# A change to a kernel

A Trainium2 kernel in raw Bass. Each change is traced through the code before it is run; then its result is given, and at the end why.

## The inputs

From the reference program:

~~~python
D_MODEL = 1024
BATCH = 1
SEQ = 256
DEPTH = 2
N_MIXERS = 2
N_A = (DEPTH + 1) // 2
N_B = DEPTH // 2
SSM_EXPAND = 2
D_INNER = SSM_EXPAND * D_MODEL
SSM_HEAD_DIM = 64
SSM_HEADS = D_INNER // SSM_HEAD_DIM
SSM_GROUPS = 8
SSM_HPG = SSM_HEADS // SSM_GROUPS
SSM_STATE = 128
CONV_K = 4
CONV_DIM = D_INNER + 2 * SSM_GROUPS * SSM_STATE
SSM_IN_DIM = D_INNER + CONV_DIM + SSM_HEADS
NORM_GROUP = D_INNER // SSM_GROUPS
CHUNK = 128
DT_MIN = 0.001
DT_MAX = 0.1
MLA_HEADS = 16
Q_LORA = 384
KV_LORA = 256
QK_NOPE = 64
QK_ROPE = 32
V_DIM = 64
QK_DIM = QK_NOPE + QK_ROPE
MLA_IN_DIM = Q_LORA + KV_LORA + QK_ROPE
ROPE_THETA = 10000.0
Q_BLOCK = 128
D_FF = 2816
EPS = 1e-6
DEPTH_2 = 1
CHUNK_2 = 64
MLSTM_HEADS = 4
MLSTM_HD = D_MODEL // MLSTM_HEADS
MLSTM_W = MLSTM_HEADS * MLSTM_HD
DIFF_HEADS = 8
DIFF_HD = D_MODEL // (2 * DIFF_HEADS)
DIFF_W = DIFF_HEADS * 2 * DIFF_HD
RET_HEADS = 4
RET_HD = D_MODEL // RET_HEADS
RET_W = RET_HEADS * RET_HD
N_IN = sum(IN_SIZES)
def setup_inputs(seed=0):
    out = dict(first_inputs(seed))
    for name, value in second_inputs(seed + 1).items():
        if name != "x":
            out[name + "_2"] = value
    return out
def setup_inputs(seed=0):
    import zlib
    import numpy as np
    out = dict(_drawn_inputs(seed))
    spreads = {}
    factors = {'mla_q_a_norm': 6.337,
     'mla_q_norm': 6.525,
     'mla_k_norm': 6.452,
     'diff_lambda_2': 5.429,
     'diff_subln_2': 2.903}
    for name, (base, spread) in spreads.items():
        noise = np.random.default_rng([zlib.crc32(name.encode()), seed]).standard_normal(out[name].shape)
        drawn = base * np.exp(spread * noise) if base else spread * noise
        out[name] = __import__('jax').numpy.asarray(drawn.astype(out[name].dtype))
    for name, factor in factors.items():
        out[name] = (out[name] * factor).astype(out[name].dtype)
    return out
~~~

## The kernel

This version passes the check below. Parts that the changes do not touch are left out, as marked.

~~~python
import math
from contextlib import ExitStack
import numpy as np
import concourse.bass as bass
from concourse import mybir
FP32 = mybir.dt.float32
FP32R = mybir.dt.float32r
I32 = mybir.dt.int32
ALU = mybir.AluOpType
ACT = mybir.ActivationFunctionType
AX = mybir.AxisListType
P = 128
SEQ = 256
NT = SEQ // P
DM = 1024
KD = DM // P
EPS = 1e-6
FF = 2816
FCH = 256
NFF = FF // FCH
SLOTS = 3
BLK = 2048
BIG = 1e30
D_INNER, SSM_HEADS, SSM_P, SSM_N, SSM_G = 2048, 32, 64, 128, 8
SSM_R = SSM_HEADS // SSM_G
XBC = D_INNER + 2 * SSM_G * SSM_N
CONV_K = 4
# ... lines 28 to 33 left out
LH, LD = 4, 256
LDV = LD + 1
DH, DHD = 8, 64
# ... lines 37 to 43 left out
LAM_INIT = 0.8 - 0.6 * math.exp(-0.3 * 0)
TRI = 3 * P
class Block:
    def __init__(self, size, loads):
        self.size, self.loads = size, loads
# ... lines 49 to 71 left out
    def link(self, ins):
        self.mark(ins)
        self.wait()
def build(nc, x, positions, norm_w, ffn_w_gate, ffn_w_up, ffn_w_down, ssm_w_in, ssm_conv_w,
# ... lines 76 to 80 left out
    with ctx:
        ctx.enter_context(nc.allow_non_contiguous_dma(reason="small tables and narrow columns"))
        def sb(name, shape, dt=FP32, where=ctx):
            return where.enter_context(nc.sbuf_tensor(name, shape, dt))
        def sem(name):
            return ctx.enter_context(nc.semaphore(name))
        def sems(prefix, names):
            return {n: sem(f"{prefix}_{n}") for n in names.split()}
        blocks = []
# ... lines 90 to 105 left out
        def natural_blocks(w, c0, chunks, width=512):
# ... lines 107 to 126 left out
        N = {}
# ... lines 128 to 173 left out
        whi = [sb(f"whi{s}", [P, BLK], FP32R) for s in range(SLOTS)]
        wlo = [sb(f"wlo{s}", [P, BLK], FP32R) for s in range(SLOTS)]
        raw_loaded = [sem(f"raw_loaded{s}") for s in range(SLOTS)]
        hi_done, lo_done, block_used = sem("hi_done"), sem("lo_done"), sem("block_used")
        xs_ = sb("x_sb", [P, NT, DM])
        xn = sb("xn", [P, NT, DM])
        XTh = sb("XTh", [P, KD, SEQ], FP32R)
# ... lines 181 to 186 stand in the diff
        cols = [sb(f"cols{i}", [P, P]) for i in range(3)]
        s_x, s_rows, s_rowt, s_rowc, s_const, s_out, s_gain = (
# ... lines 189 to 198 left out
        PS = ctx.enter_context(nc.psum_tensor("PS", [P, 8, 512], FP32))
        psD = PS[:, 0:4, :]
        psG = PS[:, 4:6, :]
        psT = PS[:, 6, :]
        psS = PS[:, 7, :]
# ... lines 204 to 206 left out
        ff_s = sb("ff_s", [P, NT, FCH])
        ff_a = sb("ff_a", [P, NT, FCH])
        aTh = sb("aTh", [P, 2 * SEQ], FP32R)
        aTl = sb("aTl", [P, 2 * SEQ], FP32R)
        stat = sb("stat", [P, NT])
        var = sb("var", [P, NT])
# ... lines 213 to 235 left out
        def wait_block(pe, n, it=0):
            pe.wait_ge(lo_done, n + 1 + SLOTS * it)
# ... lines 238 to 241 left out
        def mul_rows(pe, n, it, k0, nk, width, banks, first, last, Xh=XTh, Xl=XTl, ready=None):
            s = n % SLOTS
            wait_block(pe, n, it)
            for k in range(nk):
                if ready is not None:
                    pe.wait_ge(*ready(k0 + k))
                sl = slice(k * width, (k + 1) * width)
                for t in range(NT):
                    ts_ = slice(t * P, (t + 1) * P)
                    m = mm3(pe, banks[t], Xh[:, k0 + k, ts_], Xl[:, k0 + k, ts_], whi[s][:, sl], wlo[s][:, sl],
                            first and k == 0, last and k == nk - 1)
            m.then_inc(block_used, 1)
            return m
# ... lines 255 to 268 left out
        def mul_features(pe, n, bank):
            s = n % SLOTS
            wait_block(pe, n)
            for c in range(2):
                for k in range(KD):
                    sl = slice(k * 2 * P + c * P, k * 2 * P + (c + 1) * P)
                    o = bank[:, c * SEQ:(c + 1) * SEQ]
                    pe.matmul(o, whi[s][:, sl], XTh[:, k, :], start=(k == 0), stop=False)
                    pe.matmul(o, whi[s][:, sl], XTl[:, k, :], start=False, stop=False)
                    m = pe.matmul(o, wlo[s][:, sl], XTh[:, k, :], start=False, stop=(k == KD - 1))
            m.then_inc(block_used, 1)
            return m
        def mul_first_features(pe, n, norm):
            s = n % SLOTS
            wait_block(pe, n)
            for k in range(KD):
                pe.wait_ge(*normed(norm, k))
# ... lines 286 to 291 stand in the diff
            m.then_inc(block_used, 1)
        def features(i):
# ... lines 294 to 360 left out
        def hi_upto(act, at, n):
            while at.n <= min(n, NB - 1):
                split_hi(act, at.n)
                at.n += 1
        def lo_upto(dve, at, n):
            while at.n <= min(n, NB - 1):
                split_lo(dve, at.n)
                at.n += 1
# ... lines 369 to 381 left out
        def norm_act(act, i, col):
            S = S_N
# ... lines 384 to 394 left out
        def norm_dve(dve, i, col, update=None):
            S = S_N
# ... lines 397 to 417 left out
        def norm_pool(pool, i):
            S = S_N
# ... lines 420 to 423 left out
        def norm_pe(pe, i):
            S = S_N
# ... lines 426 to 475 left out
        psum_ = sb("prob_sum", [P, NT, MH])
        rsum = sb("rsum", [P, NT, MH])
# ... lines 478 to 485 stand in the diff
        expa = sb("expa", [SSM_HEADS, 1], where=ssm_ctx)
        dskip = sb("dskip", [P, SSM_HEADS], where=ssm_ctx)
        hcol = sb("hcol", [P, 2, NT, SSM_HEADS], where=ssm_ctx)
        xs_t = sb("xs_t", [P, 3, 2, SEQ], where=ssm_ctx)
        zs = sb("zs", [P, NT, D_INNER], where=ssm_ctx)
        decay = sb("decay", [P, SSM_R * TRI], where=ssm_ctx)
        mix = sb("mix", [P, SSM_R * TRI], where=ssm_ctx)
        cb = sb("cb", [P, TRI], where=ssm_ctx)
        dxs = sb("dxs", [P, 2, NT, SSM_R * SSM_P], where=ssm_ctx)
        gss = sb("gss", [P, SSM_G, NT], where=ssm_ctx)
        gvar = sb("gvar", [P, SSM_G, NT], where=ssm_ctx)
        grstd = sb("grstd", [P, SSM_G, NT], where=ssm_ctx)
        sq_junk = ff_s
        with ExitStack() as sub:
            BC = sb("BC", [P, 2 * SSM_G, SEQ], where=sub)
            xs_nat = sb("xs_nat", [P, NT, D_INNER], where=sub)
        with ExitStack() as sub:
# ... lines 503 to 509 stand in the diff
        def xbc_tiles(i):
# ... lines 511 to 529 stand in the diff
                            c = (kind * NT + t) * SSM_HEADS
                            m = pe.transpose(psS[:, c:c + SSM_HEADS], hrow[:, row, t * P:(t + 1) * P],
                                             ident[0:SSM_HEADS, 0:SSM_HEADS])
                    m.then_inc(A["dtN"], 1)
                b = i - 10
                if b >= 0:
                    pe.wait_ge(A["silu"], 8 + b + 1)
                    if b >= 2:
                        pe.wait_ge(A["nat"], b - 1)
                    for t in range(NT):
                        for c in range(2):
# ... lines 541 to 566 stand in the diff
            def outputs(g):
# ... lines 568 to 593 stand in the diff
                pe.wait_ge(A["gs"], g + 1)
                if g >= 2:
# ... lines 596 to 610 left out
        def conv_act(act, S, i, n, tiles, taps, bias, dst, prev):
            if n is not None:
                act.wait_ge(block_used, n + 1)
                if i >= 2:
                    act.wait_ge(S["silu"], i - 1)
                for c in range(2):
                    m = act.activation(conv_acc[:, i % 2, c, :], features(i)[:, c, :], ACT.Identity,
                                       scale=taps(tiles[c], CONV_K - 1), bias=bias(tiles[c]))
                m.then_inc(S["acc"], 1)
            if prev is not None:
                act.wait_ge(S["tap"], i)
                act.activation(prev, conv_acc[:, (i - 1) % 2, :, :], ACT.Silu).then_inc(S["silu"], 1)
        def conv_dve(dve, own, S, i, tiles, taps):
            dve.wait_ge(S["acc"], i + 1)
            for j in range(CONV_K - 2, -1, -1):
# ... lines 626 to 632 left out
                else:
                    m.then_inc(S["tap"], 1)
        def ssm_taps(ct, j):
            return cols[1][:, j * (XBC // P) + ct:j * (XBC // P) + ct + 1]
# ... lines 637 to 653 stand in the diff
                    prev = xs_t[:, (i - 9) % 3, :, :]
                    if i - 9 >= 3:
                        act.wait_ge(A["turned"], i - 9 - 2)
# ... lines 657 to 660 left out
            for b in range(6, 8):
                ssm_nat(act, b)
# ... lines 663 to 670 stand in the diff
                        act.activation(sq_junk[:, t, :], zs[:, t, g * 256:(g + 1) * 256], ACT.Square,
                                       accum_out=gss[:, g, t:t + 1]).then_inc(A["sq"], 1)
                k = g + 2
                if k < 8 and k % 2:
                    act.wait_ge(block_used, nz + k + 1)
                    q = k // 2
                    act.activation(zs[:, :, q * 512:(q + 1) * 512], psD[:, (2 * q) % 4:(2 * q) % 4 + 2, :], ACT.Silu)\
                       .then_inc(A["z"], 1)
            for g in range(SSM_G):
                hi_upto(act, at, no + g + 1)
                act.wait_ge(A["gt"], g + 1)
                for c in range(2):
                    k = 2 * g + c
                    act.activation(gTh[:, k, :], psG[:, g % 2, c * SEQ:(c + 1) * SEQ], ACT.Copy,
                                   scale=cols[0][:, 112 + k:113 + k]).then_inc(A["gh"], 1)
            hi_upto(act, at, no + 9)
        def ssm_nat(act, b):
            act.wait_ge(A["turned"], b + 1)
            act.activation(xs_nat[:, :, b * 256:(b + 1) * 256],
                           psG[:, b % 2, :].rearrange("p (t n) -> p t n", t=NT), ACT.Copy).then_inc(A["nat"], 1)
        def ssm_dve(dve, at, own):
# ... lines 692 to 761 stand in the diff
                    m.then_inc(A["gs"], 1)
            for g in range(SSM_G):
                lo_upto(dve, at, no + g + 1)
                dve.wait_ge(A["gh"], 2 * g + 2)
                for c in range(2):
                    k = 2 * g + c
                    m = dve.scalar_tensor_tensor(out=gTl[:, k, :], in0=psG[:, g % 2, c * SEQ:(c + 1) * SEQ],
                                                 scalar=cols[0][:, 112 + k:113 + k], in1=gTh[:, k, :].bitcast(FP32),
                                                 op0=ALU.mult, op1=ALU.subtract)
# ... lines 771 to 794 stand in the diff
        v_nat = sb("v_nat", [P, NT, MH, DV], where=mla_ctx)
# ... lines 796 to 811 left out
        RW = KVL + DR
# ... lines 813 to 1006 left out
            dve.tensor_scalar(hvar[:, 2, :], hss[:, 2, :], 1.0 / DR, EPS, ALU.mult, ALU.add).then_inc(M["var"], 1)
# ... lines 1008 to 1071 left out
        b2 = ExitStack()
        QK = sb("QK", [P, 2 * KD, SEQ], where=b2)
# ... lines 1074 to 1079 left out
        lam_row = sb("lam_row", [P, 4, DHD], where=b2)
        sub_row = sb("sub_row", [P, 2 * DHD], where=b2)
        gbias = sb("gbias", [LH, 2], where=b2)
        lcol = sb("lcol", [P, 2, NT, LH], where=b2)
        lsum = sb("lsum", [P, 2], where=b2)
# ... lines 1085 to 1092 left out
        with ExitStack() as sub:
            gate_w = sb("gate_w", [P, TRI], where=sub)
            W = sb("W", [P, TRI], where=sub)
# ... lines 1096 to 1099 left out
            AW = sb("AW", [P, TRI], where=sub)
            AWT = sb("AWT", [P, TRI], where=sub)
# ... lines 1102 to 1108 stand in the diff
            mul_rows(pe, n, 0, 0, 4, 512, banks, True, False)
            mul_rows(pe, n + 1, 0, 4, 4, 512, banks, False, True)
# ... lines 1111 to 1122 left out
        def values_T(pe, h, width):
            v = V[:, :, h * width:(h + 1) * width]
            pe.matmul(PS[:, 6, 0:width], W[:, 0:P], v[:, 0, :], start=True, stop=True)
            pe.matmul(PS[:, 7, 0:width], W[:, P:2 * P], v[:, 0, :], start=True, stop=False)
            return pe.matmul(PS[:, 7, 0:width], W[:, 2 * P:TRI], v[:, 1, :], start=False, stop=True)
# ... lines 1128 to 1147 stand in the diff
                        for t in range(NT):
                            c = (k * NT + t) * LH
                            m = pe.transpose(psS[:, c:c + LH], grow[:, r, t * P:(t + 1) * P], ident[0:LH, 0:LH])
                    m.then_inc(B["gcolt"], 1)
            for c in range(2):
                pe.wait_ge(B["tap"], 6 + 2 * c)
                chunk(pe, N["mv"] + 2 * c, c)
            pe.wait_ge(B["silu"], 8)
            pe.wait_ge(B["gcol"], 1)
# ... lines 1157 to 1255 left out
        def squares_act(act, at, i, width, banks):
            act.wait_ge(B["o"], i + 1)
            for t in range(NT):
                act.activation(ff_s[:, t, 0:width], banks[t], ACT.Square, accum_out=oss[:, i, t:t + 1]).then_inc(B["sq"], 1)
        def features_act(act, at, n):
            for i in range(8):
                hi_upto(act, at, n + i + 2)
                act.wait_ge(block_used, n + i + 1)
                act.activation(QK[:, 2 * i:2 * i + 2, :], PS[:, i % 4, :].rearrange("p (c n) -> p c n", c=2), ACT.Copy)\
# ... lines 1265 to 1286 stand in the diff
                hi_upto(act, at, N["mo"] + h + 2)
                act.wait_ge(B["seg"], h + 1)
                act.activation(gate_w[:, :], gate_w[:, :], ACT.Exp, scale=-1.0).then_inc(B["w"], 1)
# ... lines 1290 to 1298 left out
            for h in range(DH + 1):
                hi_upto(act, at, N["gd"] + h // 2 + 2)
                if h < DH:
                    act.wait_ge(B["nm"], h + 1)
                    for t, sl in enumerate((slice(0, P), slice(P, TRI))):
                        for c in range(2):
                            act.activation(U[:, h % 2, c, sl], U[:, h % 2, c, sl], ACT.Exp, scale=DHD ** -0.5,
                                           bias=dnm[:, h % 2, t, c:c + 1],
# ... lines 1307 to 1362 left out
        def head_norm_dve(dve, own, i, width, eps_scale=None):
            dve.wait_ge(B["sq"], NT * (i + 1))
            if eps_scale is None:
                dve.tensor_scalar(ovar[:, i, :], oss[:, i, :], 1.0 / width, EPS, ALU.mult, ALU.add).then_inc(B["var"], 1)
            else:
                own.link(dve.tensor_tensor(ovar[:, i, :], oss[:, i, :], eps_scale, ALU.mult))
                own.link(dve.tensor_tensor(ovar[:, i, :], ovar[:, i, :], eps_scale, ALU.mult))
                dve.tensor_scalar(ovar[:, i, :], ovar[:, i, :], 1.0 / width, EPS, ALU.mult, ALU.add).then_inc(B["var"], 1)
            dve.wait_ge(B["r"], i + 1)
        def gate_out_dve(dve, first):
            for c in range(2):
                dve.wait_ge(B["gev"], first + c)
                dve.tensor_tensor(xn[:, :, c * 512:(c + 1) * 512], xn[:, :, c * 512:(c + 1) * 512],
                                  GT[:, :, c * 512:(c + 1) * 512], ALU.mult).then_inc(B["hs"], 1)
        def b2_dve(dve, at, own):
            lo_upto(dve, at, N["if"] + 2)
# ... lines 1379 to 1421 stand in the diff
                lo_upto(dve, at, N["mo"] + h + 1)
                dve.wait_ge(B["s"], h + 1)
                if h:
                    dve.wait_ge(B["W"], h)
# ... lines 1426 to 1428 left out
                m.then_inc(B["seg"], 1)
# ... lines 1430 to 1520 left out
                dve.tensor_tensor(W[:, :], psG[:, 0, 0:TRI], rdec[:, h, :], ALU.mult).then_inc(B["W"], 1)
# ... lines 1522 to 1539 left out
            dve.tensor_tensor(Y[:, :, :], Y[:, :, :], GT[:, :, :], ALU.add).then_inc(B["yv"], 1)
# ... lines 1541 to 1543 left out
                pool.tensor_tensor(gate_w[:, :], gate_w[:, :], causal[:, :], ALU.mult).then_inc(B["wm"], 1)
# ... lines 1545 to 1670 left out
            post_act(act, 1, 7, NB)
        @block.vector
# ... lines 1673 to 1678 stand in the diff
            norm_dve(dve, 0, 0)
            ffn_dve(dve, 0, at, own)
# ... lines 1681 to 1739 left out
~~~

## The check

Each version is built for the chip and then run in the instruction-level simulator with its race detector on. The run must end, and the outputs must be finite and agree with the reference within bounds. A version can fail by a data race, a semaphore race, a deadlock, NaN or inf, wrong values, a read of memory that it has not written, or a refusal by the build. The simulator fills memory that was never written with NaN and refuses most reads of bytes that still belong to an earlier tile.

## Change 1, to the kernel above

~~~diff
--- before.py
+++ after.py
@@ -181,6 +181,7 @@
         XTl = sb("XTl", [P, KD, SEQ], FP32R)
         ident = sb("ident", [P, P])
         causal = sb("causal", [P, TRI])
+        ident_r = sb("ident_r", [SSM_HEADS, SSM_HEADS], FP32R)
         neghalf = sb("neghalf", [P, 16])
         ones = sb("ones", [P, SEQ])
         rows = [sb(f"rows{i}", [P, P]) for i in range(3)]
@@ -286,6 +287,16 @@
                 for c in range(2):
                     sl = slice(k * 2 * P + c * P, k * 2 * P + (c + 1) * P)
                     o = psG[:, c, 0:SEQ]
+                    pe.matmul(o, whi[s][:, sl], XTh[:, k, :], start=(k == 0), stop=False)
+                    pe.matmul(o, whi[s][:, sl], XTl[:, k, :], start=False, stop=False)
+                    m = pe.matmul(o, wlo[s][:, sl], XTh[:, k, :], start=False, stop=(k == KD - 1))
+            m.then_inc(block_used, 1)
+        def mul_narrow(pe, n, parts):
+            s, size = n % SLOTS, blocks[n].size // KD
+            wait_block(pe, n)
+            for o, c0, width in parts:
+                for k in range(KD):
+                    sl = slice(k * size + c0, k * size + c0 + width)
                     pe.matmul(o, whi[s][:, sl], XTh[:, k, :], start=(k == 0), stop=False)
                     pe.matmul(o, whi[s][:, sl], XTl[:, k, :], start=False, stop=False)
                     m = pe.matmul(o, wlo[s][:, sl], XTh[:, k, :], start=False, stop=(k == KD - 1))
@@ -478,8 +489,8 @@
         notyet = sb("notyet", [P, TRI])
         ssm_ctx = ExitStack()
         conv_acc = sb("conv_acc", [P, 2, 2, SEQ])
-        dt_nat = ff_a[:, :, 0:SSM_HEADS]
         hrow = sb("hrow", [SSM_HEADS, 8, SEQ], where=ssm_ctx)
+        acs_hi, acs_lo = aTh[0:SSM_HEADS, 0:SEQ], aTl[0:SSM_HEADS, 0:SEQ]
         H_X, H_E, H_LN, H_D, H_Q, H_DT, H_DA, H_ACS = range(8)
         dtb = sb("dtb", [SSM_HEADS, 1], where=ssm_ctx)
         alog = sb("alog", [SSM_HEADS, 1], where=ssm_ctx)
@@ -503,7 +514,7 @@
             gTh = sb("gTh", [P, D_INNER // P, SEQ], FP32R, where=sub)
             gTl = sb("gTl", [P, D_INNER // P, SEQ], FP32R, where=sub)
         ssm_ctx.close()
-        A = sems("ssm", "in dtn dtt xb e dta dtN coln acc tap silu turned nat z b seg cbm e_done m dx y yz sq var r gs "
+        A = sems("ssm", "in xb e dta dtN coln acc tap silu turned nat z b cbm e_done m dx y y_read yz sq var r gs "
                         "gt gh gl")
         NXB = 16
         HALF = SSM_R * SEQ
@@ -511,19 +522,24 @@
             return (16 + 2 * i, 17 + 2 * i) if i < 8 else (2 * (i - 8), 2 * (i - 8) + 1)
         def ssm_pe(pe):
             nd, nx, nz, no = N["dt"], N["bc"], N["z"], N["ssm_out"]
+            def z_block(k):
+                q, h = k // 2, k % 2
+                if h == 0:
+                    if q < 2:
+                        pe.wait_ge(A["tap"], 14 + 2 * q)
+                    else:
+                        pe.wait_ge(A["z"], q - 1)
+                mul_rows(pe, nz + k, 0, 4 * h, 4, 512, [psD[:, (2 * q) % 4 + t, :] for t in range(NT)], h == 0, h == 1)
             mul_first_features(pe, N["bc0"], 1)
-            mul_rows(pe, nd, 0, 0, KD, SSM_HEADS, [psT[:, 0:SSM_HEADS], psS[:, 0:SSM_HEADS]], True, True)
-            mul_features(pe, nx + 1, psD[:, 1, :])
-            pe.wait_ge(A["dtn"], 1)
-            for t in range(NT):
-                m = pe.transpose(psT[0:SSM_HEADS, t * P:(t + 1) * P], dt_nat[:, t, :], ident[:, :])
-            m.then_inc(A["dtt"], 1)
+            mul_narrow(pe, nd, [(psT[0:SSM_HEADS, 0:SEQ], 0, SSM_HEADS)])
             for i in range(NXB + 2):
-                if 2 <= i < NXB:
+                if i == NXB:
+                    z_block(0)
+                if 1 <= i < NXB:
                     if i >= 4:
                         pe.wait_ge(A["tap"], i - 3)
                     mul_features(pe, nx + i, psD[:, i % 4, :])
-                if i == 4:
+                if i == 6:
                     pe.wait_ge(A["dta"], 1)
                     for kind, row in enumerate((H_DT, H_ACS)):
                         for t in range(NT):
@@ -541,26 +557,19 @@
                             m = pe.transpose(psG[:, b % 2, t * SEQ + c * P:t * SEQ + (c + 1) * P],
                                              xs_t[:, b % 3, c, t * P:(t + 1) * P], ident[:, :])
                     m.then_inc(A["turned"], 1)
-            def z_block(k):
-                q, h = k // 2, k % 2
-                if h == 0:
-                    if q < 2:
-                        pe.wait_ge(A["tap"], 14 + 2 * q)
-                    else:
-                        pe.wait_ge(A["z"], q - 1)
-                mul_rows(pe, nz + k, 0, 4 * h, 4, 512, [psD[:, (2 * q) % 4 + t, :] for t in range(NT)], h == 0, h == 1)
             def scores(g):
                 if g == 0:
                     pe.wait_ge(A["coln"], 1)
                     pe.wait_ge(A["nat"], 8)
                 else:
-                    pe.wait_ge(A["seg"], g)
+                    pe.wait_ge(A["e_done"], g)
                     pe.wait_ge(A["cbm"], g)
                 for r in range(SSM_R):
                     h = g * SSM_R + r
-                    pe.matmul(psG[:, r // 2, (r % 2) * SEQ:(r % 2 + 1) * SEQ],
-                              ident[0:SSM_HEADS, h:h + 1].to_broadcast([SSM_HEADS, P]), hrow[:, H_ACS, :],
-                              start=True, stop=True)
+                    one = ident_r[:, h:h + 1].to_broadcast([SSM_HEADS, P])
+                    o = psG[:, r // 2, (r % 2) * SEQ:(r % 2 + 1) * SEQ]
+                    pe.matmul(o, one, acs_hi[:, :], start=True, stop=False)
+                    pe.matmul(o, one, acs_lo[:, :], start=False, stop=True)
                 pe.matmul(psT[:, 0:SEQ], BC[:, g, 0:P], BC[:, SSM_G + g, :], start=True, stop=True)
                 pe.matmul(psT[:, SEQ:TRI], BC[:, g, P:SEQ], BC[:, SSM_G + g, P:SEQ], start=True, stop=True)\
                   .then_inc(A["b"], 1)
@@ -568,26 +577,24 @@
                 pe.wait_ge(A["m"], g + 1)
                 pe.wait_ge(A["dx"], g + 1)
                 if g >= 1:
-                    pe.wait_ge(A["yz"], g)
+                    pe.wait_ge(A["y_read"], g)
                 W = SSM_R * SSM_P
                 for t in range(NT):
-                    pe.matmul(psS[:, t * W:(t + 1) * W], ident[:, :], dxs[:, g % 2, t, :], start=True, stop=False)
                     for r in range(SSM_R):
                         o = psS[:, t * W + r * SSM_P:t * W + (r + 1) * SSM_P]
                         hc = slice((g * SSM_R + r) * SSM_P, (g * SSM_R + r + 1) * SSM_P)
                         m = pe.matmul(o, mix[:, r * SEQ + t * P:r * SEQ + (t + 1) * P], xs_nat[:, 0, hc],
-                                      start=False, stop=(t == 0 and r == 3))
+                                      start=True, stop=(t == 0))
                         if t == 1:
                             m = pe.matmul(o, mix[:, HALF + r * P:HALF + (r + 1) * P], xs_nat[:, 1, hc],
-                                          start=False, stop=(r == 3))
+                                          start=False, stop=True)
                 m.then_inc(A["y"], 1)
             scores(0)
-            z_block(0)
             z_block(1)
             for g in range(SSM_G):
-                outputs(g)
                 if g + 1 < SSM_G:
                     scores(g + 1)
+                outputs(g)
                 if g + 2 < 8:
                     z_block(g + 2)
             def turn(g):
@@ -637,17 +644,17 @@
         def ssm_act(act, at, own):
             nd, nx, nz, no = N["dt"], N["bc"], N["z"], N["ssm_out"]
             hi_upto(act, at, nd + 2)
-            act.wait_ge(block_used, nd + 1)
-            act.activation(dt_nat, PS[:, 6:8, 0:SSM_HEADS], ACT.Copy).then_inc(A["dtn"], 1)
-            hi_upto(act, at, nd + 3)
             act.wait_ge(A["in"], 48)
             act.activation(expa[:, :], alog[:, :], ACT.Exp).then_inc(A["e"], 1)
-            act.wait_ge(A["xb"], 1)
-            act.activation(hrow[:, H_E, :], hrow[:, H_Q, :], ACT.Exp, scale=-1.0).then_inc(A["e"], 1)
-            act.wait_ge(A["e"], 2)
-            act.activation(hrow[:, H_LN, :], hrow[:, H_E, :], ACT.Ln, bias=ones[0:SSM_HEADS, 0:1]).then_inc(A["e"], 1)
             for i in range(NXB + 1):
                 hi_upto(act, at, nx + i + 2)
+                if i == 1:
+                    act.wait_ge(A["xb"], 1)
+                    act.activation(hrow[:, H_E, :], hrow[:, H_Q, :], ACT.Exp, scale=-1.0).then_inc(A["e"], 1)
+                if i == 2:
+                    act.wait_ge(A["e"], 2)
+                    act.activation(hrow[:, H_LN, :], hrow[:, H_E, :], ACT.Ln, bias=ones[0:SSM_HEADS, 0:1])\
+                       .then_inc(A["e"], 1)
                 if i - 1 < 8:
                     prev = BC[:, 2 * (i - 1):2 * i, :] if i else None
                 else:
@@ -663,8 +670,16 @@
             for g in range(-1, SSM_G):
                 hi_upto(act, at, nz + g + 3)
                 if g + 1 < SSM_G:
-                    act.wait_ge(A["seg"], g + 2)
-                    act.activation(decay[:, :], decay[:, :], ACT.Exp).then_inc(A["e_done"], 1)
+                    act.wait_ge(A["b"], g + 2)
+                    if g >= 0:
+                        act.wait_ge(A["m"], g + 1)
+                    for s, c0 in enumerate((0, P)):
+                        for r in range(SSM_R):
+                            h = (g + 1) * SSM_R + r
+                            o = decay[:, r * SEQ:(r + 1) * SEQ] if s == 0 else decay[:, HALF + r * P:HALF + (r + 1) * P]
+                            m = act.activation(o, psG[:, r // 2, (r % 2) * SEQ + c0:(r % 2 + 1) * SEQ], ACT.Exp,
+                                               bias=hcol[:, 1, s, h:h + 1])
+                    m.then_inc(A["e_done"], 1)
                 if g >= 0:
                     act.wait_ge(A["yz"], g + 1)
                     for t in range(NT):
@@ -692,70 +707,75 @@
             nd, nx, nz, no = N["dt"], N["bc"], N["z"], N["ssm_out"]
             H = SSM_HEADS
             lo_upto(dve, at, nd + 2)
-            dve.wait_ge(A["in"], 48)
-            dve.wait_ge(A["dtt"], 1)
-            own.link(dve.tensor_scalar(hrow[:, H_X, :], psT[0:H, 0:SEQ], dtb[:, 0:1], None, ALU.add))
-            dve.scalar_tensor_tensor(out=hrow[:, H_Q, :], in0=hrow[:, H_X, :], scalar=-1.0, in1=hrow[:, H_X, :],
-                                     op0=ALU.mult, op1=ALU.max).then_inc(A["xb"], 1)
-            lo_upto(dve, at, nd + 3)
-            dve.wait_ge(A["e"], 3)
-            own.link(dve.tensor_scalar(hrow[:, H_D, :], hrow[:, H_E, :], 1.0, -1.0, ALU.add, ALU.add))
-            own.link(dve.tensor_scalar(hrow[:, H_Q, :], hrow[:, H_D, :], 1e-30, None, ALU.max))
-            own.link(dve.reciprocal(hrow[:, H_Q, :], hrow[:, H_Q, :]))
-            own.link(dve.tensor_tensor(hrow[:, H_Q, :], hrow[:, H_Q, :], hrow[:, H_E, :], ALU.mult))
-            own.link(dve.tensor_tensor(hrow[:, H_Q, :], hrow[:, H_Q, :], hrow[:, H_LN, :], ALU.mult))
-            own.link(dve.scalar_tensor_tensor(out=hrow[:, H_D, :], in0=hrow[:, H_D, :], scalar=0.0,
-                                              in1=hrow[:, H_E, :], op0=ALU.is_equal, op1=ALU.mult))
-            own.link(dve.tensor_tensor(hrow[:, H_Q, :], hrow[:, H_Q, :], hrow[:, H_D, :], ALU.add))
-            own.link(dve.scalar_tensor_tensor(out=hrow[:, H_DT, :], in0=hrow[:, H_X, :], scalar=0.0,
-                                              in1=hrow[:, H_Q, :], op0=ALU.max, op1=ALU.add))
-            own.link(dve.tensor_scalar(hrow[:, H_DA, :], hrow[:, H_DT, :], expa[:, 0:1], -1.0, ALU.mult, ALU.mult))
-            dve.tensor_tensor_scan(out=hrow[:, H_ACS, :], data0=ones[0:H, :], data1=hrow[:, H_DA, :], initial=0.0,
-                                   op0=ALU.mult, op1=ALU.add).then_inc(A["dta"], 1)
+            def dt_input():
+                dve.wait_ge(A["in"], 48)
+                dve.wait_ge(block_used, nd + 1)
+                own.link(dve.tensor_scalar(hrow[:, H_X, :], psT[0:H, 0:SEQ], dtb[:, 0:1], None, ALU.add))
+                dve.scalar_tensor_tensor(out=hrow[:, H_Q, :], in0=hrow[:, H_X, :], scalar=-1.0, in1=hrow[:, H_X, :],
+                                         op0=ALU.mult, op1=ALU.max).then_inc(A["xb"], 1)
+            def dt_quotient():
+                dve.wait_ge(A["e"], 2)
+                own.link(dve.tensor_scalar(hrow[:, H_D, :], hrow[:, H_E, :], 1.0, -1.0, ALU.add, ALU.add))
+                own.link(dve.tensor_scalar(hrow[:, H_Q, :], hrow[:, H_D, :], 1e-30, None, ALU.max))
+                own.link(dve.reciprocal(hrow[:, H_Q, :], hrow[:, H_Q, :]))
+                own.link(dve.tensor_tensor(hrow[:, H_Q, :], hrow[:, H_Q, :], hrow[:, H_E, :], ALU.mult))
+            def dt_value():
+                dve.wait_ge(A["e"], 3)
+                own.link(dve.tensor_tensor(hrow[:, H_Q, :], hrow[:, H_Q, :], hrow[:, H_LN, :], ALU.mult))
+                own.link(dve.scalar_tensor_tensor(out=hrow[:, H_D, :], in0=hrow[:, H_D, :], scalar=0.0,
+                                                  in1=hrow[:, H_E, :], op0=ALU.is_equal, op1=ALU.mult))
+                own.link(dve.tensor_tensor(hrow[:, H_Q, :], hrow[:, H_Q, :], hrow[:, H_D, :], ALU.add))
+                own.link(dve.scalar_tensor_tensor(out=hrow[:, H_DT, :], in0=hrow[:, H_X, :], scalar=0.0,
+                                                  in1=hrow[:, H_Q, :], op0=ALU.max, op1=ALU.add))
+            def decay_sums():
+                own.link(dve.tensor_scalar(hrow[:, H_DA, :], hrow[:, H_DT, :], expa[:, 0:1], -1.0, ALU.mult, ALU.mult))
+                own.link(dve.tensor_tensor_scan(out=hrow[:, H_ACS, :], data0=ones[0:H, :], data1=hrow[:, H_DA, :],
+                                                initial=0.0, op0=ALU.mult, op1=ALU.add))
+                own.link(dve.tensor_copy(acs_hi[:, :], hrow[:, H_ACS, :]))
+                dve.tensor_tensor(acs_lo[:, :], hrow[:, H_ACS, :], acs_hi[:, :].bitcast(FP32), ALU.subtract)\
+                   .then_inc(A["dta"], 1)
+            dt_input()
             for i in range(NXB):
                 lo_upto(dve, at, nx + i + 2)
                 conv_dve(dve, own, A, i, xbc_tiles(i), ssm_taps)
-                if i == 5:
+                if i == 1:
+                    dt_quotient()
+                if i == 2:
+                    dt_value()
+                if i == 3:
+                    decay_sums()
+                if i == 7:
                     dve.wait_ge(A["dtN"], 1)
-                    dve.tensor_copy(hcol[:, :, :, :].rearrange("p k t h -> p (k t h)"), psS[:, 0:4 * H])\
-                       .then_inc(A["coln"], 1)
+                    dve.tensor_copy(hcol[:, 0, :, :].rearrange("p t h -> p (t h)"), psS[:, 0:NT * H])
+                    dve.tensor_scalar(hcol[:, 1, :, :].rearrange("p t h -> p (t h)"), psS[:, NT * H:2 * NT * H], -1.0,
+                                      None, ALU.mult).then_inc(A["coln"], 1)
             dve.wait_ge(A["coln"], 1)
             for g in range(-1, SSM_G):
                 gs = slice(g * 256, (g + 1) * 256)
                 lo_upto(dve, at, nz + g + 3)
-                if g >= 0:
-                    dve.wait_ge(A["y"], g + 1)
-                    dve.wait_ge(A["z"], g // 2 + 1)
-                    dve.tensor_tensor(zs[:, :, gs], psS.rearrange("p (t n) -> p t n", t=NT), zs[:, :, gs], ALU.mult)\
-                       .then_inc(A["yz"], 1)
                 if g + 1 < SSM_G:
                     dve.wait_ge(A["b"], g + 2)
-                    if g >= 0:
-                        dve.wait_ge(A["m"], g + 1)
-                    for s, (c0, w) in enumerate(((0, SEQ), (P, P))):
-                        for r in range(SSM_R):
-                            h = (g + 1) * SSM_R + r
-                            o = decay[:, r * SEQ:(r + 1) * SEQ] if s == 0 else decay[:, HALF + r * P:HALF + (r + 1) * P]
-                            m = dve.tensor_scalar(o, psG[:, r // 2, (r % 2) * SEQ + c0:(r % 2) * SEQ + c0 + w],
-                                                  hcol[:, 1, s, h:h + 1], 0.0, ALU.subtract, ALU.min)
-                    m.then_inc(A["seg"], 1)
                     dve.tensor_tensor(cb[:, :], psT[:, 0:TRI], causal[:, :], ALU.mult).then_inc(A["cbm"], 1)
+                if g >= 0:
+                    dx = dxs[:, g % 2, :, :]
+                    dve.wait_ge(A["y"], g + 1)
+                    dve.tensor_tensor(dx, psS.rearrange("p (t n) -> p t n", t=NT), dx, ALU.add).then_inc(A["y_read"], 1)
+                    dve.wait_ge(A["z"], g // 2 + 1)
+                    dve.wait_ge(A["y_read"], g + 1)
+                    dve.tensor_tensor(zs[:, :, gs], dx, zs[:, :, gs], ALU.mult).then_inc(A["yz"], 1)
+                if g + 1 < SSM_G:
+                    dve.wait_ge(A["e_done"], g + 2)
+                    dve.wait_ge(A["cbm"], g + 2)
+                    for part, w, k in ((slice(0, HALF), SEQ, slice(0, SEQ)), (slice(HALF, SSM_R * TRI), P, slice(SEQ, TRI))):
+                        m = dve.scalar_tensor_tensor(out=mix[:, part].rearrange("p (r n) -> p r n", n=w),
+                                                     in0=decay[:, part].rearrange("p (r n) -> p r n", n=w), scalar=1.0,
+                                                     in1=cb[:, k].unsqueeze(1).to_broadcast([P, SSM_R, w]),
+                                                     op0=ALU.min, op1=ALU.mult)
+                    m.then_inc(A["m"], 1)
                 if g >= 0:
                     dve.wait_ge(A["sq"], 2 * g + 2)
                     dve.tensor_scalar(gvar[:, g, :], gss[:, g, :], 1.0 / 256, EPS, ALU.mult, ALU.add)\
                        .then_inc(A["var"], 1)
-                if g + 1 < SSM_G:
-                    dve.wait_ge(A["e_done"], g + 2)
-                    dve.wait_ge(A["cbm"], g + 2)
-                    for s in range(NT):
-                        for r in range(SSM_R):
-                            h = (g + 1) * SSM_R + r
-                            sl = slice(r * SEQ, (r + 1) * SEQ) if s == 0 else slice(HALF + r * P, HALF + (r + 1) * P)
-                            m = dve.scalar_tensor_tensor(out=mix[:, sl], in0=decay[:, sl], scalar=hcol[:, 0, s, h:h + 1],
-                                                         in1=cb[:, 0:SEQ] if s == 0 else cb[:, SEQ:TRI],
-                                                         op0=ALU.mult, op1=ALU.mult)
-                    m.then_inc(A["m"], 1)
-                if g >= 0:
                     dve.wait_ge(A["r"], g + 1)
                     for t in range(NT):
                         m = dve.tensor_scalar(zs[:, t, gs], zs[:, t, gs], grstd[:, g, t:t + 1], None, ALU.mult)
@@ -771,24 +791,29 @@
                 m.then_inc(A["gl"], 1)
             lo_upto(dve, at, no + 9)
         def ssm_pool(pool):
-            def skip(g):
+            def by_head(g, col):
+                return col[:, g * SSM_R:(g + 1) * SSM_R].unsqueeze(2).to_broadcast([P, SSM_R, SSM_P])
+            def inputs(g):
                 if g >= 2:
-                    pool.wait_ge(A["y"], g - 1)
+                    pool.wait_ge(A["yz"], g - 1)
+                x = [xs_nat[:, t, g * 256:(g + 1) * 256].rearrange("p (r n) -> p r n", r=SSM_R) for t in range(NT)]
                 for t in range(NT):
-                    m = pool.tensor_tensor(dxs[:, g % 2, t, :].rearrange("p (r n) -> p r n", r=SSM_R),
-                                           xs_nat[:, t, g * 256:(g + 1) * 256].rearrange("p (r n) -> p r n", r=SSM_R),
-                                           dskip[:, g * SSM_R:(g + 1) * SSM_R].unsqueeze(2)
-                                           .to_broadcast([P, SSM_R, SSM_P]), ALU.mult)
+                    pool.tensor_tensor(dxs[:, g % 2, t, :].rearrange("p (r n) -> p r n", r=SSM_R), x[t],
+                                       by_head(g, dskip), ALU.mult)
+                for t in range(NT):
+                    m = pool.tensor_tensor(x[t], x[t], by_head(g, hcol[:, 0, t, :]), ALU.mult)
                 m.then_inc(A["dx"], 1)
             pool.wait_ge(A["in"], 48)
-            pool.wait_ge(A["nat"], 8)
-            skip(0)
-            skip(1)
+            pool.wait_ge(A["coln"], 1)
+            for g in range(2):
+                pool.wait_ge(A["nat"], g + 1)
+                inputs(g)
             for g in range(SSM_G):
                 pool.wait_ge(A["var"], g + 1)
                 pool.tensor_tensor(grstd[:, g, :], gvar[:, g, :], neghalf[:, 0:NT], ALU.pow).then_inc(A["r"], 1)
                 if g + 2 < SSM_G:
-                    skip(g + 2)
+                    pool.wait_ge(A["nat"], g + 3)
+                    inputs(g + 2)
         mla_ctx = ExitStack()
         q_nat = sb("q_nat", [P, NT, MH, DQ], where=mla_ctx)
         k_nat = sb("k_nat", [P, NT, MH, DQ], where=mla_ctx)
@@ -1102,7 +1127,7 @@
         b2.close()
         grow = Y[0:LH, :, :].rearrange("p t (r n) -> p (t r) n", n=SEQ)
         G_F, G_E, G_LN, G_D, G_Q, G_I, G_B, G_CM = range(8)
-        B = sems("b2", "in ifn ift x0 e gr gcolt gcol acc tap silu cp gev vone hs yv fcp s seg w wm W o sq var r h "
+        B = sems("b2", "in x0 e gr gcolt gcol acc tap silu cp gev vone hs yv fcp s seg w wm W o sq var r h "
                        "lt lh ll dm nm de aw at atc ssq lam dtab rtab zsq zvar zr")
         def chunk(pe, n, pair):
             banks = [psD[:, 2 * pair + t, :] for t in range(NT)]
@@ -1128,20 +1153,13 @@
         def b2_pe(pe):
             pe_n = N["if"]
             mul_first_features(pe, N["mqk0"], 6)
-            mul_rows(pe, pe_n, 0, 0, KD, 2 * LH, [psT[:, 0:2 * LH], psS[:, 0:2 * LH]], True, True)
-            mul_features(pe, N["mqk"] + 1, psD[:, 1, :])
-            pe.wait_ge(B["ifn"], 1)
-            for k in range(2):
-                for t in range(NT):
-                    c = k * SEQ + t * P
-                    m = pe.transpose(psT[0:LH, c:c + P], ff_a[:, t, k * LH:(k + 1) * LH], ident[:, :])
-            m.then_inc(B["ift"], 1)
+            mul_narrow(pe, pe_n, [(psT[0:LH, 0:SEQ], 0, LH), (psS[0:LH, 0:SEQ], LH, LH)])
             for i in range(8):
                 if i >= 4:
                     pe.wait_ge(B["tap"], i - 3)
-                if i >= 2:
+                if i:
                     mul_features(pe, N["mqk"] + i, psD[:, i % 4, :])
-                if i == 3:
+                if i == 7:
                     pe.wait_ge(B["gr"], 1)
                     pe.wait_ge(B["e"], 3)
                     for k, r in enumerate((G_D, G_LN)):
@@ -1265,22 +1283,22 @@
                    .then_inc(B["fcp"], 1)
         def b2_act(act, at, own):
             hi_upto(act, at, N["if"] + 2)
-            act.wait_ge(block_used, N["if"] + 1)
-            act.activation(ff_a[:, :, 0:2 * LH], PS[:, 6:8, 0:2 * LH], ACT.Copy).then_inc(B["ifn"], 1)
-            hi_upto(act, at, N["if"] + 3)
-            act.wait_ge(B["x0"], 1)
-            act.activation(grow[:, G_E, :], grow[:, G_Q, :], ACT.Exp, scale=-1.0).then_inc(B["e"], 1)
-            act.wait_ge(B["e"], 1)
-            act.activation(grow[:, G_LN, :], grow[:, G_E, :], ACT.Ln, bias=ones[0:LH, 0:1]).then_inc(B["e"], 1)
-            act.wait_ge(B["gr"], 1)
-            act.activation(grow[:, G_LN, :], grow[:, G_Q, :], ACT.Exp, scale=-1.0).then_inc(B["e"], 1)
-            act.wait_ge(B["lam"], 1)
-            act.activation(lsum[:, :], lsum[:, :], ACT.Exp).then_inc(B["lam"], 1)
             n = N["mqk"]
             for i in range(9):
                 hi_upto(act, at, n + i + 2)
-                conv_act(act, B, i, (n + i if i else N["mqk0"]) if i < 8 else None, (2 * i, 2 * i + 1), b2_taps, lambda ct: 0.0, None,
-                         QK[:, 2 * (i - 1):2 * i, :] if i else None)
+                if i == 1:
+                    act.wait_ge(B["x0"], 1)
+                    act.activation(grow[:, G_E, :], grow[:, G_Q, :], ACT.Exp, scale=-1.0).then_inc(B["e"], 1)
+                if i == 2:
+                    act.wait_ge(B["e"], 1)
+                    act.activation(grow[:, G_LN, :], grow[:, G_E, :], ACT.Ln, bias=ones[0:LH, 0:1]).then_inc(B["e"], 1)
+                if i == 6:
+                    act.wait_ge(B["gr"], 1)
+                    act.activation(grow[:, G_LN, :], grow[:, G_Q, :], ACT.Exp, scale=-1.0).then_inc(B["e"], 1)
+                    act.wait_ge(B["lam"], 1)
+                    act.activation(lsum[:, :], lsum[:, :], ACT.Exp).then_inc(B["lam"], 1)
+                conv_act(act, B, i, (n + i if i else N["mqk0"]) if i < 8 else None, (2 * i, 2 * i + 1), b2_taps,
+                         lambda ct: 0.0, None, QK[:, 2 * (i - 1):2 * i, :] if i else None)
             Vh = V[:, :, :].rearrange("p t (h n) -> p t h n", n=LDV)
             values_act(act, at, N["mv"], 0, lambda c: Vh[:, :, 2 * c:2 * c + 2, 0:LD])
             for h in range(LH):
@@ -1379,43 +1397,56 @@
             dve.wait_ge(B["in"], 80)
             Vh = V[:, :, :].rearrange("p t (h n) -> p t h n", n=LDV)
             dve.memset(Vh[:, :, :, LD:LDV], 1.0).then_inc(B["vone"], 1)
-            for k in range(2):
-                m = dve.tensor_tensor(ff_s[:, 0, k * DHD:(k + 1) * DHD], lam_row[:, 2 * k, :], lam_row[:, 2 * k + 1, :],
-                                      ALU.mult)
-            own.link(m)
-            dve.tensor_reduce(out=lsum[:, :], in_=ff_s[:, 0, 0:2 * DHD].rearrange("p (k n) -> p k n", k=2), axis=AX.X,
-                              op=ALU.add).then_inc(B["lam"], 1)
-            own.link(dve.tensor_scalar(sub_row[:, :], sub_row[:, :], 1.0 - LAM_INIT, None, ALU.mult))
-            dve.wait_ge(B["ift"], 1)
-            dve.tensor_scalar(grow[:, G_I, :], psT[0:LH, 0:SEQ], gbias[:, 0:1], None, ALU.add)
-            own.link(dve.tensor_scalar(grow[:, G_F, :], psT[0:LH, SEQ:2 * SEQ], gbias[:, 1:2], None, ALU.add))
-            dve.scalar_tensor_tensor(out=grow[:, G_Q, :], in0=grow[:, G_F, :], scalar=-1.0, in1=grow[:, G_F, :],
-                                     op0=ALU.mult, op1=ALU.max).then_inc(B["x0"], 1)
-            lo_upto(dve, at, N["if"] + 3)
-            dve.wait_ge(B["e"], 2)
-            own.link(dve.tensor_scalar(grow[:, G_D, :], grow[:, G_E, :], 1.0, -1.0, ALU.add, ALU.add))
-            own.link(dve.tensor_scalar(grow[:, G_Q, :], grow[:, G_D, :], 1e-30, None, ALU.max))
-            own.link(dve.reciprocal(grow[:, G_Q, :], grow[:, G_Q, :]))
-            own.link(dve.tensor_tensor(grow[:, G_Q, :], grow[:, G_Q, :], grow[:, G_E, :], ALU.mult))
-            own.link(dve.tensor_tensor(grow[:, G_Q, :], grow[:, G_Q, :], grow[:, G_LN, :], ALU.mult))
-            own.link(dve.scalar_tensor_tensor(out=grow[:, G_D, :], in0=grow[:, G_D, :], scalar=0.0,
-                                              in1=grow[:, G_E, :], op0=ALU.is_equal, op1=ALU.mult))
-            own.link(dve.tensor_tensor(grow[:, G_Q, :], grow[:, G_Q, :], grow[:, G_D, :], ALU.add))
-            own.link(dve.scalar_tensor_tensor(out=grow[:, G_F, :], in0=grow[:, G_F, :], scalar=0.0,
-                                              in1=grow[:, G_Q, :], op0=ALU.min, op1=ALU.subtract))
-            own.link(dve.tensor_tensor_scan(out=grow[:, G_B, :], data0=ones[0:LH, :], data1=grow[:, G_F, :],
-                                            initial=0.0, op0=ALU.mult, op1=ALU.add))
-            own.link(dve.tensor_tensor(grow[:, G_D, :], grow[:, G_I, :], grow[:, G_B, :], ALU.subtract))
-            own.link(dve.tensor_tensor_scan(out=grow[:, G_CM, :], data0=grow[:, G_D, :], data1=grow[:, G_D, :],
-                                            initial=0.0, op0=ALU.max, op1=ALU.max))
-            dve.tensor_tensor(grow[:, G_Q, :], grow[:, G_B, :], grow[:, G_CM, :], ALU.add).then_inc(B["gr"], 1)
+            def lambda_input():
+                for k in range(2):
+                    m = dve.tensor_tensor(ff_a[:, 0, k * DHD:(k + 1) * DHD], lam_row[:, 2 * k, :],
+                                          lam_row[:, 2 * k + 1, :], ALU.mult)
+                own.link(m)
+                dve.tensor_reduce(out=lsum[:, :], in_=ff_a[:, 0, 0:2 * DHD].rearrange("p (k n) -> p k n", k=2), axis=AX.X,
+                                  op=ALU.add).then_inc(B["lam"], 1)
+                own.link(dve.tensor_scalar(sub_row[:, :], sub_row[:, :], 1.0 - LAM_INIT, None, ALU.mult))
+            def gate_input():
+                dve.wait_ge(block_used, N["if"] + 1)
+                dve.tensor_scalar(grow[:, G_I, :], psT[0:LH, 0:SEQ], gbias[:, 0:1], None, ALU.add)
+                own.link(dve.tensor_scalar(grow[:, G_F, :], psS[0:LH, 0:SEQ], gbias[:, 1:2], None, ALU.add))
+                dve.scalar_tensor_tensor(out=grow[:, G_Q, :], in0=grow[:, G_F, :], scalar=-1.0, in1=grow[:, G_F, :],
+                                         op0=ALU.mult, op1=ALU.max).then_inc(B["x0"], 1)
+            def gate_quotient():
+                dve.wait_ge(B["e"], 1)
+                own.link(dve.tensor_scalar(grow[:, G_D, :], grow[:, G_E, :], 1.0, -1.0, ALU.add, ALU.add))
+                own.link(dve.tensor_scalar(grow[:, G_Q, :], grow[:, G_D, :], 1e-30, None, ALU.max))
+                own.link(dve.reciprocal(grow[:, G_Q, :], grow[:, G_Q, :]))
+                own.link(dve.tensor_tensor(grow[:, G_Q, :], grow[:, G_Q, :], grow[:, G_E, :], ALU.mult))
+            def gate_value():
+                dve.wait_ge(B["e"], 2)
+                own.link(dve.tensor_tensor(grow[:, G_Q, :], grow[:, G_Q, :], grow[:, G_LN, :], ALU.mult))
+                own.link(dve.scalar_tensor_tensor(out=grow[:, G_D, :], in0=grow[:, G_D, :], scalar=0.0,
+                                                  in1=grow[:, G_E, :], op0=ALU.is_equal, op1=ALU.mult))
+                own.link(dve.tensor_tensor(grow[:, G_Q, :], grow[:, G_Q, :], grow[:, G_D, :], ALU.add))
+                own.link(dve.scalar_tensor_tensor(out=grow[:, G_F, :], in0=grow[:, G_F, :], scalar=0.0,
+                                                  in1=grow[:, G_Q, :], op0=ALU.min, op1=ALU.subtract))
+            def gate_sums():
+                own.link(dve.tensor_tensor_scan(out=grow[:, G_B, :], data0=ones[0:LH, :], data1=grow[:, G_F, :],
+                                                initial=0.0, op0=ALU.mult, op1=ALU.add))
+                own.link(dve.tensor_tensor(grow[:, G_D, :], grow[:, G_I, :], grow[:, G_B, :], ALU.subtract))
+                own.link(dve.tensor_tensor_scan(out=grow[:, G_CM, :], data0=grow[:, G_D, :], data1=grow[:, G_D, :],
+                                                initial=0.0, op0=ALU.max, op1=ALU.max))
+                dve.tensor_tensor(grow[:, G_Q, :], grow[:, G_B, :], grow[:, G_CM, :], ALU.add).then_inc(B["gr"], 1)
+            gate_input()
             for i in range(8):
                 lo_upto(dve, at, N["mqk"] + i + 2)
                 conv_dve(dve, own, B, i, (2 * i, 2 * i + 1), b2_taps)
+                if i == 1:
+                    gate_quotient()
+                if i == 2:
+                    gate_value()
                 if i == 3:
-                    dve.wait_ge(B["gcolt"], 1)
-                    dve.tensor_copy(lcol[:, :, :, :].rearrange("p k t h -> p (k t h)"), psS[:, 0:4 * LH])\
-                       .then_inc(B["gcol"], 1)
+                    gate_sums()
+                if i == 4:
+                    lambda_input()
+            dve.wait_ge(B["gcolt"], 1)
+            dve.tensor_copy(lcol[:, :, :, :].rearrange("p k t h -> p (k t h)"), psS[:, 0:4 * LH])\
+               .then_inc(B["gcol"], 1)
             lo_upto(dve, at, N["mv"] + 5)
             dve.wait_ge(B["gcol"], 1)
             for h in range(LH):
@@ -1673,6 +1704,8 @@
         def _(dve):
             at, own = Position(), Chain(dve, dve_own)
             mla_tables_dve(dve, own)
+            dve.wait_ge(s_const, 4)
+            dve.tensor_copy(ident_r[:, :], ident[0:SSM_HEADS, 0:SSM_HEADS])
             lo_upto(dve, at, 1)
             dve.wait_ge(s_rowc, 3)
             dve.wait_ge(s_const, 4)
~~~

### Trace

1. Hunks in order.
- `ident_r`, [32, 32] FP32R, 128 B per partition.
- `mul_narrow` writes [width, SEQ] products.
- `dt_nat` goes; `acs_hi`, `acs_lo` alias `aTh`, `aTl`.
- SSM semaphores: `dtn`, `dtt`, `seg` go, `y_read` comes.
- `ssm_pe`: narrow dt product, transposes at i == 6, `z_block(0)` at i == 16, FP32R row broadcast, scores before outputs, no skip matmul.
- `ssm_act`: Exp and Ln move into the loop; decay is now Exp straight from `psG` with a bias.
- `ssm_dve`: dt work is split, `hcol[:, 1]` is negated, clamp follows the exp.
- `ssm_pool`: skip product plus in-place dt scaling of `xs_nat`.
- b2: the same narrow gates, lambda scratch moves to `ff_a`.
- vector block: copy into `ident_r`.

2. Is `ident_r` written before PE reads it? DVE waits `s_const` 4 and copies it. PE reads it in `scores(0)` after `pe.wait_ge(A["coln"], 1)`, which a much later DVE instruction increments. DVE is a strict FIFO, so the copy lies behind that increment. The output is FP32R, matching the FP32R moving operand.

3. `mul_narrow` at dt: size is 32, `o` is `psT[0:32, 0:256]`, and the stationary slice k*32..k*32+32 matches the row layout that `mul_rows` used with width 32. Eight k steps have start only at k 0. In b2 the size is 8: gates go to `psT[0:4]` from c0 0 and `psS[0:4]` from c0 4, in separate banks. One `block_used` increment follows, as before. DVE reads behind `block_used, nd + 1` or `N["if"] + 1`.

4. Can the dt chain deadlock? DVE runs `dt_input` (`xb` 1), then conv 0. ACT at i=1 waits `xb` 1 and raises `e` to 2; at i=2 it raises `e` to 3. DVE after conv 1 waits `e` 2, after conv 2 waits `e` 3, and after conv 3 raises `dta`. PE at i=6 waits `dta`, having already issued features 0 to 6, while conv 3 needs only feature 3. DVE at i=7 waits `dtN` after conv 7; PE issues feature 7 right after the transposes. No cycle appears. The order of the two activations also puts each before that trip's `conv_act`, so `acc` never blocks `e`.

5. Do `acs_hi` and `acs_lo` overwrite live data? The FFN used `aTh` and `aTl` before norm 1; the write at i=3 follows features whose inputs need that norm, so the earlier PE reads are finished. Copy, then subtract with the bitcast, are joined by `own.link`. PE sees both through `dta` and `coln`. Users in unprinted lines cannot be checked.

6. `z_block(0)` at i=16 waits `tap` 14. Features 12 and 13 occupied banks 0 and 1, which it overwrites, and tap 14 covers convs 0 to 13. Conv 13 needs ACT trip 13, whose wait is `turned` 2, given at PE i=11. Block nz was split at i=14. It can run before turns 6 and 7.

7. Loop by hand. PE: scores(0), z_block(1), scores(1), outputs(0), z_block(2). ACT at g=-1 waits `b` 1, gives `e_done` 1, then takes z pair 0 behind nz+2. DVE at g=-1 gives `cbm` 1 and, after `e_done` 1, `m` 1. scores(1) waits `e_done` 1 and `cbm` 1: met. outputs(0) waits `m` 1 and `dx` 1. At g=0 DVE sees `b` 2, gives `cbm` 2, waits `y` 1, gives `y_read` 1 and `yz` 1; ACT meanwhile waits `b` 2 and `m` 1 and gives `e_done` 2. Middle: ACT at g=3 needs z_block(5), which PE issues after outputs(3); that wants `m` 4, given by DVE at g=2. Last: outputs(7) wants `m` 8, from DVE at g=6, with `e_done` 8 from ACT at g=6. All are reachable.

8. Is `mix` overwritten under PE? At g, DVE writes mix for g+1 only after `dve.wait_ge(A["y"], g + 1)`, which marks outputs(g) complete. `decay` is rewritten after `m` g+1. `psG` is rewritten after `e_done`, `psT` after `cbm`, `psS` after `y_read`. These waits also separate the engines by bank, as the Trainium skill's PSUM page demands; the later `turn` writes to `psG` follow outputs(7), hence `e_done` 8.

9. The PSUM page says `first_mm` clears written bits over the whole bank per quadrant. In outputs, t=0 is one matmul per region. For t=1, the start matmul is followed immediately by its accumulating partner, before another start. In scores, hi then lo for each r are adjacent too. No open group is cut.

10. Pool: `inputs(g)` reads `xs_nat` columns g behind `nat` g+1, writes `dxs`, then scales in place. Each core stays in its own partitions, so the GPSIMD cross-core hazard does not arise. `hcol` is behind `coln`. Reuse of `dxs[g % 2]` waits `yz` g-1, i.e. DVE's last read. PE reads the scaled values after `dx`. Algebraically, dt moves from mix to x, and the skip still uses unscaled x: the first pair of multiplies comes first in the queue.

11. DVE adds `psS` into `dx` in place, with one PSUM input, then waits `y_read` before rereading it. `mix` takes two SBUF inputs starting at partition 0, so the two-quadrant hang does not arise.

12. Numbers: `psG` holds acs[t] and the bias is -acs[s], giving acs[t] - acs[s]. Previously this was clamped to 0 before Exp. Now, for t < s within a diagonal block, the argument is positive and can span 127 steps. With dt near 0.1 and a large A it could pass 88 and give inf. Then `op0=ALU.min` with 1.0 gives 1, and the masked `cb` gives 0; no NaN follows. Causal entries are at most 1. Only a check of intermediate infinities would object, and the size of `alog` is not printed. The question stays partly open.

13. b2: `x0` then `e` 1, 2 follow the same pattern; `gr` comes after conv 3, `lam` after conv 4, ACT waits both at i=6. Ln's result is overwritten after `gr`, past its DVE read. PE transposes into `psS` at i=7 after `gr` and `e` 3, past the gate read. DVE takes `gcolt` after conv 7, whose feature was issued before the transposes. Blocks through mv+1 are already split for chunk 0. `ff_a` was the gate scratch earlier, now free.

14. Weighing: no wait is unmet, and no unordered access was found. The riskiest new access is the in-place scaling of `xs_nat` against PE, closed by `pe.wait_ge(A["dx"], g + 1)`. The remaining risk is an infinite intermediate in `decay`, which the minimum absorbs. The forecast is a pass, with NaN or inf as the second candidate.

Verdict before the run: it passes the check (chance of passing: 71 in 100).

### Result

The version produced NaN or inf.

~~~text
NonfiniteError: dt.float32@PS_set+2048:[[4096, 128], [1, 256]]_acted has 1088 nonfinite elements, 3.3203125%
~~~

## Trying a fix

Step 12 found it. Row stride 4096 and offset 2048 name `psG` bank 0; [1, 256] means r 0, s 0. Exp yields 1088 nonfinite elements before `ALU.min`. ScalarE must clamp first: Relu of acs[s] - acs[t], then Exp with scale -1, needs positive `hcol[:, 1]`.

~~~diff
--- before.py
+++ after.py
@@ -515,5 +515,5 @@
             gTl = sb("gTl", [P, D_INNER // P, SEQ], FP32R, where=sub)
         ssm_ctx.close()
-        A = sems("ssm", "in xb e dta dtN coln acc tap silu turned nat z b cbm e_done m dx y y_read yz sq var r gs "
+        A = sems("ssm", "in xb e dta dtN coln acc tap silu turned nat z b seg cbm e_done m dx y y_read yz sq var r gs "
                         "gt gh gl")
         NXB = 16
@@ -678,7 +678,9 @@
                             h = (g + 1) * SSM_R + r
                             o = decay[:, r * SEQ:(r + 1) * SEQ] if s == 0 else decay[:, HALF + r * P:HALF + (r + 1) * P]
-                            m = act.activation(o, psG[:, r // 2, (r % 2) * SEQ + c0:(r % 2 + 1) * SEQ], ACT.Exp,
-                                               bias=hcol[:, 1, s, h:h + 1])
-                    m.then_inc(A["e_done"], 1)
+                            m = act.activation(o, psG[:, r // 2, (r % 2) * SEQ + c0:(r % 2 + 1) * SEQ], ACT.Relu,
+                                               scale=-1.0, bias=hcol[:, 1, s, h:h + 1])
+                    m.then_inc(A["seg"], 1)
+                    act.wait_ge(A["seg"], g + 2)
+                    act.activation(decay[:, :], decay[:, :], ACT.Exp, scale=-1.0).then_inc(A["e_done"], 1)
                 if g >= 0:
                     act.wait_ge(A["yz"], g + 1)
@@ -747,7 +749,6 @@
                 if i == 7:
                     dve.wait_ge(A["dtN"], 1)
-                    dve.tensor_copy(hcol[:, 0, :, :].rearrange("p t h -> p (t h)"), psS[:, 0:NT * H])
-                    dve.tensor_scalar(hcol[:, 1, :, :].rearrange("p t h -> p (t h)"), psS[:, NT * H:2 * NT * H], -1.0,
-                                      None, ALU.mult).then_inc(A["coln"], 1)
+                    dve.tensor_copy(hcol[:, :, :, :].rearrange("p k t h -> p (k t h)"), psS[:, 0:4 * H])\
+                       .then_inc(A["coln"], 1)
             dve.wait_ge(A["coln"], 1)
             for g in range(-1, SSM_G):
~~~

Relu makes every Exp argument at most zero, so `decay` stays between 0 and 1; causal values are unchanged and the rest is masked. `seg` rises once per group and orders the last Relu before Exp, while `e_done` still follows all `psG` reads. The new risks are Relu support, one more semaphore, and a numerical or race fault in later groups that the first stop hid. A pass is the likelier outcome. Chance of passing: 82 in 100.

The patched version failed with a data race.

~~~text
RaceCondition: Single-core race (core 0)
WRITE(cb) without proper synchronization with prior op READ(cb) which is DVE instruction #234, but this WRITE is only synchronized with DVE instructions through #233.
Prior Instruction I-2814 : DVE TensorScalarPtr wait:S[ssm_cbm]>=1 out=[dt.float32@mix_set:[[1536, 128], [1, 1024]]] in=[dt.float32@decay_set:[[1536, 128], [1, 1024]], 1, dt.float32@cb_set:[[384, 128], [0, 4], [1, 256]]] op0=AluOpType.min reverse0=False op1=AluOpType.mult reverse1=False apply_transpose=False is_tensor_scalar_addr=False is_scalar_tensor_tensor=True is_tensor_tensor_scan=False negate_second_output=False 
Current Instruction I-2819 : DVE TensorTensor wait:S[ssm_b]>=2 out=[dt.float32@cb_set:[[384, 128], [1, 384]]] in=[dt.float32@PS_set+3072:[[4096, 128], [1, 384]], dt.float32@causal_set:[[384, 128], [1, 384]]] op=AluOpType.mult  update:S[ssm_cbm]++1
~~~

### A second try, on top of the first

The nonfinite fault is gone; the run went past it and shows another that it hid. I-2819, at g = 0, writes `cb` for group 1 and waits only for `ssm_b` 2. I-2814, DVE instruction #234, read `cb` for group 0 into `mix`. Scores(1) follows `e_done` and `cbm`, not that read, and DVE order counts only through #233. The change dropped `dve.wait_ge(A["m"], g + 1)` together with the DVE subtraction. `m` rises on the last `mix` instruction, so that wait before the write covers both reads. In Pool's `inputs` the skip products read `xs_nat`, and the in-place products, which read it themselves, overwrite it with no wait. The message does not name this pair, but a semaphore `skip` between them orders it as well.

~~~diff
--- before.py
+++ after.py
@@ -515,5 +515,5 @@
             gTl = sb("gTl", [P, D_INNER // P, SEQ], FP32R, where=sub)
         ssm_ctx.close()
-        A = sems("ssm", "in xb e dta dtN coln acc tap silu turned nat z b seg cbm e_done m dx y y_read yz sq var r gs "
+        A = sems("ssm", "in xb e dta dtN coln acc tap silu turned nat z b seg cbm e_done m skip dx y y_read yz sq var r gs "
                         "gt gh gl")
         NXB = 16
@@ -757,4 +757,6 @@
                 if g + 1 < SSM_G:
                     dve.wait_ge(A["b"], g + 2)
+                    if g >= 0:
+                        dve.wait_ge(A["m"], g + 1)
                     dve.tensor_tensor(cb[:, :], psT[:, 0:TRI], causal[:, :], ALU.mult).then_inc(A["cbm"], 1)
                 if g >= 0:
@@ -800,6 +802,8 @@
                 x = [xs_nat[:, t, g * 256:(g + 1) * 256].rearrange("p (r n) -> p r n", r=SSM_R) for t in range(NT)]
                 for t in range(NT):
-                    pool.tensor_tensor(dxs[:, g % 2, t, :].rearrange("p (r n) -> p r n", r=SSM_R), x[t],
-                                       by_head(g, dskip), ALU.mult)
+                    m = pool.tensor_tensor(dxs[:, g % 2, t, :].rearrange("p (r n) -> p r n", r=SSM_R), x[t],
+                                           by_head(g, dskip), ALU.mult)
+                m.then_inc(A["skip"], 1)
+                pool.wait_ge(A["skip"], g + 1)
                 for t in range(NT):
                     m = pool.tensor_tensor(x[t], x[t], by_head(g, hcol[:, 0, t, :]), ALU.mult)
~~~

At g the wait asks for `m` g+1, which DVE raised one trip earlier, so it cannot deadlock. `skip` rises once per call of `inputs`, in group order, so its count matches g+1. The added semaphore replaces one that the change removed, so the total should fit. Left are accesses in later groups or in b2 that no run has reached, such as the scratch moved to `ff_a`. A pass is more likely than not. Chance of passing: 80 in 100.

The patched version passed the check.

The pass, not run on a chip, confirms the patches together. The overflow is cured: Relu bounds the argument before Exp, and `m` orders the `cb` rewrite. Each group pays a Relu pass and a `seg` wait on ScalarE, and the negated `hcol[:, 1]` is undone; `op0=ALU.min` with 1.0 has become redundant. The pair `A["skip"]` answers no message and was not tested alone, so its need is not proven.

## Why change 1 failed

Before the change, `ALU.subtract, ALU.min` against 0.0 stood in front of Exp and protected it. The check's message rejects an activation's result, so a later minimum comes too late. On a chip, not run, `min` with 1.0 and a `cb` of 0 would turn an infinite value into 0, by the code's arithmetic.

The second rule: where an instruction on VectorE overwrites a tile that it does not itself read, as with `cb`, the detector wants a wait or an explicit drain between it and the earlier read on that engine. The removed `dve.wait_ge(A["m"], g + 1)` gave `cb` that.

The trace in hindsight. Step 12 found the mechanism, and its arithmetic holds, but its weighing went wrong: it set the mechanism aside with "Only a check of intermediate infinities would object", although the check lists "NaN or inf" as a failure without limiting it to the outputs. Step 14 repeated that weighing with "which the minimum absorbs"; that protects `mix`, not the value that Exp writes to `decay`. At dt near `DT_MAX` = 0.1, 127 steps overflow once the head's rate passes about 7. The size of `alog` is not printed, so that was a strong risk rather than a proof.

The trace missed the second fault. Step 8 asks about the reuse of `mix`, `decay`, `psG`, `psT` and `psS`, but not of `cb`, whose guarding wait is among the removed lines; step 14's "no unordered access was found" is therefore false.

Step 6's "Block nz was split at i=14" assumes that z blocks directly follow the 16 conv blocks, which no printed line states. The semaphore counts recounted in steps 4 and 7 hold.

To carry over. When a clamp or mask is moved from before an Exp to after it, bound the Exp's argument over every element computed, the discarded non-causal ones included, because this check rejects a non-finite intermediate even if a later `min` would absorb it; and for each wait removed with the old lines, list every tile that it guarded.
